# A change to a kernel

A Trainium2 kernel in Tile. Each change is traced through the code before it is run; then its result is given, and at the end why.

## The inputs

From the reference program:

~~~python
D_MODEL = 1024
BATCH = 1
SEQ = 1024
DEPTH = 1
D_MIX = D_MODEL
ATTN_HEADS = 8
ATTN_HEAD_DIM = 64
ATTN_WIDTH = ATTN_HEADS * ATTN_HEAD_DIM
MLSTM_HEADS = 4
MLSTM_HEAD_DIM = 128
MLSTM_WIDTH = MLSTM_HEADS * MLSTM_HEAD_DIM
DILATED_PATTERNS = ((128, 1), (512, 4), (2048, 16))
ATTN_BLOCK = 128
ROPE_THETA = 500000.0
ROPE_DIM = ATTN_HEAD_DIM // 4
CONV_WIDTH = 4
MLSTM_CHUNK = 64
D_FF = 4 * D_MODEL
PLE_DIM = 256
RMS_EPS = 1e-6
IN_PROJ_WIDTH = 3 * ATTN_WIDTH + 4 * MLSTM_WIDTH + 2 * MLSTM_HEADS
kernel_name = "hymba_dilated_attn_mlstm_block"
_first_inputs = setup_inputs
~~~

The reference program's inputs, by name, type and shape:

~~~text
x: float32 [1, 1024, 1024]
p: float32 [1, 1, 1024, 256]
norm_mix_g: float32 [1, 1024]
w_in: float32 [1, 1024, 3592]
conv_w: float32 [1, 4, 1024]
conv_b: float32 [1, 1024]
gate_b: float32 [1, 8]
mlstm_norm_g: float32 [1, 512]
w_out: float32 [1, 1024, 1024]
norm_mlp_g: float32 [1, 1024]
w_up: float32 [1, 1024, 4096]
w_down: float32 [1, 4096, 1024]
norm_ple_g: float32 [1, 1024]
w_ple_gate: float32 [1, 1024, 1024]
w_ple: float32 [1, 256, 1024]
final_norm_g: float32 [1024]
~~~

## The kernel

This version passes the check below. Parts that the changes do not touch are left out, as marked.

~~~python
import math
from contextlib import ExitStack
import numpy as np
import concourse.bass as bass
import concourse.tile as tile
from concourse import mybir
from concourse._compat import with_exitstack
F32 = mybir.dt.float32
F32R = mybir.dt.float32r
AF = mybir.ActivationFunctionType
ALU = mybir.AluOpType
PSUM = bass.MemoryType.PSUM
DRAM = bass.MemoryType.DRAM
P = 128
D = 1024
T = 1024
KT = D // P
CH = 512
NCH = T // CH
NB = T // P
AH, AHD = 8, 64
MH, MHD = 4, 128
FF = 4096
PLE = 256
EPS = 1e-6
THETA = 500000.0
PATTERNS = ((128, 1), (512, 4), (2048, 16))
LOW = -1.0e38
GC = 2 * MH
WT = 4 * (256 + GC)
C_GMIX, C_GMLP, C_GPLE, C_GFIN = 0, 8, 16, 24
C_CW = 32
C_CB = 64
C_MG = 72
C_GB = 76
NCOL = 80
@with_exitstack
def layer_kernel(ctx, tc, xT, wqk, wv, wvg, wmv, wmqk, wmo, wout, wup, wdown, wpg, wple, pT,
                 cols, cosT, sinT, biasT, identT, maskT, lastT, belowT, outT):
    nc = tc.nc
    V, S, G, PE = nc.vector, nc.scalar, nc.gpsimd, nc.tensor
    const = ctx.enter_context(tc.tile_pool(name="const", bufs=1))
    act = ctx.enter_context(tc.tile_pool(name="act", bufs=8))
    op = ctx.enter_context(tc.tile_pool(name="op", bufs=14))
    wp_scope = ExitStack()
    wp = wp_scope.enter_context(tc.tile_pool(name="wp", bufs=3))
    dram = ctx.enter_context(tc.tile_pool(name="dram", bufs=1, space=DRAM))
    def pair(name, dt=F32R):
        t = act.tile([P, 2, T], dt, name=name, tag="act")
        return t[:, 0], t[:, 1]
    def unit(name, dt=F32R):
        return op.tile([P, T], dt, name=name, tag="op")
    ident = const.tile([P, P], F32, name="ident")
    col = const.tile([P, NCOL], F32, name="col")
    nc.sync.dma_start(col, cols)
    ones = const.tile([P, 1], F32, name="ones")
    V.memset(ones, 1.0)
    mhalf = const.tile([P, NB], F32, name="mhalf")
    V.memset(mhalf, -0.5)
    def load_w(src, name, n=KT * P, eng=V, raw=None):
        if raw is None:
            raw = wp.tile([P, WT], F32, name=name + "_r", tag="wr", bufs=1)
        nc.sync.dma_start(raw[:, :n], src)
        hi = wp.tile([P, WT], F32R, name=name + "_h", tag="wh")
        lo = wp.tile([P, WT], F32R, name=name + "_l", tag="wl")
        S.copy(hi[:, :n], raw[:, :n])
        eng.tensor_tensor(lo[:, :n], raw[:, :n], hi.bitcast(F32)[:, :n], op=ALU.subtract)
        return hi, lo
    def split(hl, src, scale=None):
        hi, lo = hl
        if scale is None:
            S.copy(hi, src)
            V.tensor_tensor(lo, src, hi.bitcast(F32), op=ALU.subtract)
        else:
            S.activation(hi, src, AF.Copy, scale=scale)
            V.scalar_tensor_tensor(lo, src, scale, hi.bitcast(F32), op0=ALU.mult, op1=ALU.subtract)
        return hl
    def mm3(ps, wh, wl, xh, xl, start, stop, more=False):
        PE.matmul(ps, wh, xh, start=start, stop=False, skip_group_check=more)
        PE.matmul(ps, wh, xl, start=False, stop=False, skip_group_check=more)
        PE.matmul(ps, wl, xh, start=False, stop=stop, skip_group_check=more)
    def proj_chunk(pool, w, acts, evac, name, c, kt_w=P, m=P, off=0):
        wh, wl = w
        n = len(acts)
        ps = pool.tile([P, CH], F32, name=name, tag="mm")
        sl = c if isinstance(c, slice) else slice(c * CH, (c + 1) * CH)
        ps = ps[:, :sl.stop - sl.start]
        for k in range(n):
            o = off + k * kt_w
            mm3(ps[:m], wh[:, o:o + m], wl[:, o:o + m], acts[k][0][:, sl], acts[k][1][:, sl], k == 0, k == n - 1)
        evac(ps, c, sl)
    def proj(*args, **kw):
        for c in range(NCH):
            proj_chunk(*args, c=c, **kw)
    def col_sum(ps, src, off=0, start=True, stop=True, n=NB):
        for j in range(n):
            PE.matmul(ps[:, off + j:off + j + 1], src[:, j * P:(j + 1) * P], ones, start=start,
                      stop=stop and (start or j == n - 1))
    def bcast_rows(ps, c, n=NB):
        for j in range(n):
            PE.transpose(ps[:, j * P:(j + 1) * P], c[:, j:j + 1].to_broadcast([P, P]), ident)
    def rstd_cols(dst, ssum, tmp):
        V.tensor_scalar(tmp, ssum, 1.0 / D, EPS, op0=ALU.mult, op1=ALU.add)
        G.tensor_tensor(dst, tmp, mhalf, op=ALU.pow)
    mixd = dram.tile([4, P, T], F32, name="mixd")
    mixmd = dram.tile([MH - 1, P, T], F32, name="mixmd")
    qkd = dram.tile([2 * MH, P, T], F32, name="qkd")
    vd = dram.tile([2, P, NB, 256], F32, name="vd")
    KD = 6
    hd = dram.tile([KD, P, T], F32, name="hd")
    hs = dram.tile([KT, P, T], F32, name="hs")
    zd = dram.tile([FF // P // 2, P, 2, T], F32, name="zd")
    ed = dram.tile([KT // 2, P, 2, T], F32, name="ed")
    sgd = dram.tile([MH, P, T], F32, name="sgd")
    arow = dram.tile([MH, T // 256, 384], F32, name="arow")
    mix_scope = ExitStack()
    sm = mix_scope.enter_context(tc.tile_pool(name="sm", bufs=4))
    pmm = mix_scope.enter_context(tc.tile_pool(name="pmm", bufs=3, space=PSUM))
    at_scope = ExitStack()
    mp = at_scope.enter_context(tc.tile_pool(name="mp", bufs=2))
    pss = at_scope.enter_context(tc.tile_pool(name="pss", bufs=2, space=PSUM))
    pst = at_scope.enter_context(tc.tile_pool(name="pst", bufs=2, space=PSUM))
    psa = at_scope.enter_context(tc.tile_pool(name="psa", bufs=1, space=PSUM))
    rstdB = sm.tile([P, T], F32, name="rstdB", bufs=1)
    rcol = sm.tile([P, NB], F32, name="rcol", bufs=1)
    Bcol = sm.tile([P, NB, MH], F32, name="Bcol", bufs=1)
    gcol = sm.tile([P, NB, GC], F32, name="gcol", bufs=1)
    Wcol = sm.tile([P, NB, MH], F32, name="Wcol", bufs=1)
    dec = sm.tile([P, MH, NB], F32, name="dec", bufs=1)
    emm = sm.tile([P, NB, MH], F32, name="emm", bufs=1)
    ghalf = sm.tile([P, MH], F32, name="ghalf", bufs=1)
    def temp(name):
        return mp.tile([P, T], F32, name=name, tag="P", bufs=4)
    X = []
    w0 = []
    for i in range(2):
        raw = unit("wr", F32)
        w0.append([wp.tile([P, WT], F32R, name="wqk_" + t, tag="w" + t) for t in "hl"])
        for at in ((slice(0, 256), slice(256, T)) if i == 0 else (slice(0, T),)):
            nc.sync.dma_start(raw[:, at], wqk[4 * i, :, at])
            if i == 0 and at.start == 0:
                xr = unit("xr", F32)
                for c in range(NCH):
                    nc.sync.dma_start(xr[:, c * CH:(c + 1) * CH], xT[0, :, c * CH:(c + 1) * CH])
            S.copy(w0[i][0][:, at], raw[:, at])
            V.tensor_tensor(w0[i][1][:, at], raw[:, at], w0[i][0].bitcast(F32)[:, at], op=ALU.subtract)
            if i == 0 and at.start == 0:
                x0 = pair("x")
                for c in range(NCH):
                    sl = slice(c * CH, (c + 1) * CH)
                    split((x0[0][:, sl], x0[1][:, sl]), xr[:, sl], col[:, C_GMIX:C_GMIX + 1])
                X.append(x0)
    ssum = psa.tile([P, CH], F32, name="ssum", tag="a")
    acc = {}
    for k in range(KT):
        if k:
            xr = unit("xr", F32)
            nc.sync.dma_start(xr, xT[k])
            X.append(split(pair("x"), xr, col[:, C_GMIX + k:C_GMIX + k + 1]))
        S.activation(xr, xr, AF.Square)
        eng = G if k in (1, 3) else V
        if eng in acc:
            eng.tensor_tensor(acc[eng], acc[eng], xr, op=ALU.add)
        else:
            acc[eng] = xr
        if k == 5:
            V.tensor_tensor(acc[V], acc[V], acc[G], op=ALU.add)
    col_sum(ssum, acc[V])
    nc.sync.dma_start(ident, identT)
    rtmp = sm.tile([P, NB], F32, name="rtmp", bufs=1)
    rstd_cols(rcol, ssum[:, :NB], rtmp)
    for c in range(NCH):
        bps = pss.tile([P, CH], F32, name="bps", tag="s")
        bcast_rows(bps, rcol[:, c * NB // 2:(c + 1) * NB // 2], NB // 2)
        S.copy(rstdB[:, c * CH:(c + 1) * CH], bps)
    S.mul(ghalf, col[:, C_MG:C_MG + MH], 0.5)
    cosS = mp.tile([P, T], F32, name="cosS", bufs=1)
    sinS = mp.tile([P, T], F32, name="sinS", bufs=1)
    biasS = mp.tile([P, T], F32, name="biasS", bufs=1)
# ... lines 180 to 182 left out
    V.tensor_tensor(cosS, cosS, rstdB, op=ALU.mult)
    V.tensor_tensor(sinS, sinS, rstdB, op=ALU.mult)
    R = 32
    def gates():
        g0, g1, g2, g3 = [unit("g", F32) for _ in range(4)]
        gb = col[:, C_GB:C_GB + 1]
        fr, t1, m, A, ir = g1[:R], g2[:R], g2[:R], g3[:R], g0[:R]
        wide = g3[:, :NB * 2 * R].rearrange("p (b g r) -> p b g r", b=NB, g=GC)
        S.copy(wide, gcol.unsqueeze(3).to_broadcast([P, NB, GC, NB]))
        for c in range(NCH):
            sl = slice(c * CH, (c + 1) * CH)
            ps = pmm.tile([P, CH], F32, name="g", tag="mm")
# ... lines 195 to 198 left out
            S.activation(ir[:, sl], ps[:R], AF.Identity, bias=gb[:R])
        V.scalar_tensor_tensor(t1, fr, -1.0, fr, op0=ALU.mult, op1=ALU.max)
        S.activation(t1, t1, AF.Exp, scale=-1.0)
        S.activation(t1, t1, AF.Ln, bias=1.0)
        V.scalar_tensor_tensor(fr, fr, 0.0, t1, op0=ALU.min, op1=ALU.subtract)
        V.tensor_tensor_scan(m, fr, ir, 0.0, op0=ALU.add, op1=ALU.max)
        G.tensor_tensor(ir, ir, m, op=ALU.subtract)
        G.tensor_tensor(fr[:, 1:], fr[:, 1:], m[:, :T - 1], op=ALU.add)
        G.tensor_tensor(fr, fr, m, op=ALU.subtract)
        mk = unit("mk", F32)[:R]
        nc.sync.dma_start(mk, maskT)
        G.tensor_tensor(fr, fr, mk, op=ALU.mult)
        V.tensor_tensor_scan(A, mk, fr, 0.0, op0=ALU.mult, op1=ALU.add)
# ... lines 212 to 216 left out
        end = sm.tile([R, 1], F32, name="end", bufs=1)
        V.tensor_tensor_reduce(mk, mk, A, 1.0, 0.0, op0=ALU.mult, op1=ALU.add, accum_out=end)
        G.tensor_tensor(ir, ir, A, op=ALU.subtract)
        return ir, m, end
    def gate_cols(ir, m, end):
        bp = pmm.tile([P, CH], F32, name="bp", tag="mm")
        for kb in range(NB):
            PE.transpose(bp[:, kb * R:(kb + 1) * R], ir[:, kb * P:(kb + 1) * P], ident[:R, :R])
            PE.transpose(bp[:, 256 + kb * R:256 + (kb + 1) * R], m[:, kb * P:(kb + 1) * P], ident[:R, :R])
        for kb in range(NB):
            S.copy(Bcol[:, kb], bp[:, kb * R + kb:kb * R + R:NB])
        S.activation(emm, bp[:, 256:512].rearrange("p (b h k) -> p b h k", b=NB, h=MH)[:, :, :, 0],
                     AF.Exp, scale=-1.0)
        bp = pmm.tile([P, CH], F32, name="bp", tag="mm")
        PE.transpose(bp[:, :R], end.to_broadcast([R, P]), ident[:R, :R])
        S.copy(dec, bp[:, :R].rearrange("p (h k) -> p h k", h=MH))
        V.tensor_tensor(Wcol, Bcol, dec.rearrange("p h k -> p k h"), op=ALU.add)
# ... lines 234 to 236 left out
    def values(src, evac, name, cw=256, eng=G):
        w = [load_w(src[i], name, n=4 * cw, eng=eng) for i in range(2)]
        for tb in range(NB):
            ps = pmm.tile([P, CH], F32, name=name + "p", tag="mm")
            ts = slice(tb * P, (tb + 1) * P)
            for k in range(KT):
                wh, wl = w[k // 4]
                o = (k % 4) * cw
                mm3(ps[:, :cw], X[k][0][:, ts], X[k][1][:, ts], wh[:, o:o + cw], wl[:, o:o + cw],
                    k == 0, k == KT - 1)
            evac(ps, tb)
    def attn_values(hf):
        VV = [[unit("vv").rearrange("p (b c) -> p b c", c=256) for _ in range(2)] for _ in range(2)]
        def ev(ps, tb):
            r = rcol[:, tb:tb + 1]
            for i in range(2):
                src = ps[:, i * P:(i + 1) * P].rearrange("p (a c) -> p a c", a=2)
                vv = VV[i][tb // 4][:, tb % 4].rearrange("p (u c) -> p u c", c=64)
                hi, lo = vv[:, 0::3], vv[:, 1:3]
                S.activation(hi, src, AF.Copy, scale=r)
                V.scalar_tensor_tensor(lo, src, r, hi.bitcast(F32), op0=ALU.mult, op1=ALU.subtract)
            if hf:
                S.activation(gcol[:, tb], ps[:, 256:256 + GC], AF.Copy, scale=r)
# ... lines 260 to 264 left out
    def rope(ps, sl):
        q = mp.tile([P, CH], F32, name="q")
        sh = mp.tile([P, CH], F32, name="sh")
        V.stream_shuffle(sh, ps, [i ^ 8 if i < 16 else i for i in range(32)])
        V.tensor_tensor(q, ps, cosS[:, sl], op=ALU.mult)
        G.tensor_tensor(sh, sh, sinS[:, sl], op=ALU.mult)
        V.tensor_tensor(q, q, sh, op=ALU.add)
        return q
    KSC = -1.0 / math.sqrt(AHD)
    KM = 0.25 / math.sqrt(MHD)
    def project_qk(p, w=None):
        QS = [unit("qs") for _ in range(2)]
        KD = [unit("kd") for _ in range(2)]
        KL = unit("kl")
        def ev_q(ps, c, sl):
            q = rope(ps, sl)
            S.copy(QS[0][0:64, sl], q[0:64])
            S.copy(QS[1][64:128, sl], q[64:128])
            V.tensor_tensor(QS[0][64:128, sl], q[0:64], QS[0][0:64, sl].bitcast(F32), op=ALU.subtract)
            V.tensor_tensor(QS[1][0:64, sl], q[64:128], QS[1][64:128, sl].bitcast(F32), op=ALU.subtract)
        def ev_k(ps, c, sl):
            q = rope(ps, sl)
            for a in range(2):
                for b in range(2):
                    S.activation(KD[a][b * 64:(b + 1) * 64, sl], q[a * 64:(a + 1) * 64], AF.Copy, scale=KSC)
            for a in range(2):
                r = slice(a * 64, (a + 1) * 64)
                V.scalar_tensor_tensor(KL[r, sl], q[r], KSC, KD[a][r, sl].bitcast(F32),
                                       op0=ALU.mult, op1=ALU.subtract)
# ... lines 294 to 300 left out
            def keep(ps, c, sl):
                S.copy(r[:, sl], ps)
                rest.append((ev, r[:, sl], c, sl))
            proj(pmm, w[i], X, keep, "qk"[i])
        def finish():
            for ev, r, c, sl in rest:
                ev(r, c, sl)
        return (QS, KD, KL), finish
    def attention(p, VV, qk):
        QS, KD, KL = qk
        for a in range(2):
            hr = slice(a * 64, (a + 1) * 64)
            lr = slice((1 - a) * 64, (2 - a) * 64)
            for j in range(NB // 2):
                av = psa.tile([P, CH], F32, name="av", tag="a")
                probs = []
                for i in (2 * j, 2 * j + 1):
# ... lines 318 to 320 left out
                    mn = sm.tile([P, 2], F32, name="mn")
                    b0 = (NB - 1 - i) * P
                    for o in range(0, nk, CH):
                        n = min(CH, nk - o)
                        s = pss.tile([P, CH], F32, name="s", tag="s")
# ... lines 326 to 332 left out
                    den = sm.tile([P, 1], F32, name="den")
# ... lines 334 to 337 left out
                for s2 in range(j + 1):
                    part = [(u, i) for u in range(2) for i in range(2) if s2 < j or u <= i]
                    tp = pst.tile([P, CH], F32, name="tp", tag="t")
# ... lines 341 to 344 left out
                    ph = mp.tile([P, CH], F32R, name="ph", tag="ph")
                    pl = mp.tile([P, CH], F32R, name="pl", tag="pl")
# ... lines 347 to 353 left out
                o = mp.tile([P, 256], F32, name="o")
# ... lines 355 to 358 left out
    def mvalues(hf, stage):
        st = {}
        def ev(ps, tb):
            if tb % 2 == 0:
                st[0] = stage("v")[:, :CH].rearrange("p (b c) -> p b c", b=2)
            S.activation(st[0][:, tb % 2], ps[:, :256], AF.Copy, scale=rcol[:, tb:tb + 1])
            if tb % 2:
                nc.sync.dma_start(vd[hf, :, tb - 1:tb + 1], st[0])
        values(wmv[hf], ev, "mv")
    def conv_silu(ct, stage):
        w = lambda j: col[:, C_CW + ct * 4 + j:C_CW + ct * 4 + j + 1]
        prev = []
        def ev(ps, c, sl):
            x, y = stage("cx"), stage("cy")[:, :CH]
            V.tensor_tensor(x[:, 3:], ps, rstdB[:, sl], op=ALU.mult)
            if c == 0:
                V.memset(x[:, :3], 0.0)
                prev.append(x)
            else:
                V.tensor_copy(x[:, :3], prev[0][:, CH:])
            V.tensor_scalar(y, x[:, 3:], w(3), col[:, C_CB + ct:C_CB + ct + 1], op0=ALU.mult, op1=ALU.add)
            for j in (2, 1, 0):
                V.scalar_tensor_tensor(y, x[:, j:j + CH], w(j), y, op0=ALU.mult, op1=ALU.add)
            t = x[:, :CH]
            S.activation(t, y, AF.Tanh, scale=0.5)
            V.scalar_tensor_tensor(y, t, 1.0, y, op0=ALU.add, op1=ALU.mult)
            nc.sync.dma_start(qkd[ct, :, sl], y)
        proj(pmm, load_w(wmqk[ct], "wm", eng=G), X, ev, "m")
    def out_gate(h, stage):
        def ev(ps, c, sl):
            sg = stage("sg")[:, :CH]
            V.tensor_tensor(sg, ps, rstdB[:, sl], op=ALU.mult)
            S.activation(sg, sg, AF.Tanh, scale=0.5)
            V.tensor_scalar(sg, sg, 1.0, ghalf[:, h:h + 1], op0=ALU.add, op1=ALU.mult)
            nc.sync.dma_start(sgd[h, :, sl], sg)
        proj(pmm, load_w(wmo[h], "wo", eng=G), X, ev, "mo")
    def stage(name):
        return mp.tile([P, CH + 3], F32, name=name, tag="stage", bufs=3)
    qk, finish = project_qk(0, w0)
    VV = attn_values(0)
# ... lines 399 to 403 left out
    VV = attn_values(1)
# ... lines 405 to 419 left out
    psst = mix_scope.enter_context(tc.tile_pool(name="psst", bufs=2, space=PSUM, reuse_waits="tile"))
    psn = mix_scope.enter_context(tc.tile_pool(name="psn", bufs=2, space=PSUM, reuse_waits="tile"))
    psf = mix_scope.enter_context(tc.tile_pool(name="psf", bufs=1, space=PSUM, reuse_waits="tile"))
    below = sm.tile([P, P], F32, name="below", bufs=1)
    nc.sync.dma_start(below, belowT)
    sp = mix_scope.enter_context(tc.tile_pool(name="sp", bufs=4, reuse_waits="tile"))
    cp = mix_scope.enter_context(tc.tile_pool(name="cp", bufs=2, reuse_waits="tile"))
    L = 2 * P
    NS = T // L - 1
    def half(name, bufs=2):
        return cp.tile([P, CH], F32, name=name, bufs=bufs)
    def stage(name):
        return sp.tile([P, CH + 3], F32, name=name, tag="stage")
    def raw(src):
        r = unit("r", F32)
        nc.sync.dma_start(r, src)
        return r
    def load_pair(src, name):
        hl = pair(name)
        for c in range(NCH):
            sl = slice(c * CH, (c + 1) * CH)
            r = stage("in")[:, :CH]
            nc.sync.dma_start(r, src[:, sl])
            split((hl[0][:, sl], hl[1][:, sl]), r)
        return hl
    def head(h):
        r = raw(qkd[h])
        q = split((unit("mq"), unit("mq")), r)
        qw = cp.tile([P, NS, L], F32, name="qw")
        nc.sync.dma_start(qw, arow[h:h + 1, 1:, :L].to_broadcast([P, NS, L]))
        S.activation(qw, qw, AF.Exp)
        V.tensor_tensor(qw, qw, r[:, L:].rearrange("p (j l) -> p j l", l=L), op=ALU.mult)
        qx = []
        for j in range(NS):
            qx.append(split([cp.tile([P, L], F32R, name=n, bufs=4) for n in ("qwh", "qwl")], qw[:, j]))
        r = raw(qkd[MH + h])
        k = split((unit("mk"), unit("mk")), r, KM)
        kw = unit("kw", F32).rearrange("p (b c) -> p b c", c=P)
        for j in range(NS):
            kt = psst.tile([P, CH], F32, name="kt", tag="st")
# ... lines 460 to 462 left out
            V.tensor_tensor(kw[:, b:b + 2], kt[:, :L].rearrange("p (b c) -> p b c", c=P),
                            Wcol[:, b:b + 2, h:h + 1].to_broadcast([P, 2, P]), op=ALU.mult)
        vv = (unit("mv"), unit("mv"))
        vr = cp.tile([P, NB, P + 1], F32, name="vr", bufs=1)
        nc.sync.dma_start(vr[:, :, :P], vd[h // 2, :, :, (h % 2) * P:(h % 2 + 1) * P])
        V.memset(vr[:, :, P:], 1.0)
        split([v.rearrange("p (b c) -> p b c", c=P) for v in vv], vr[:, :, :P])
        st = cp.tile([P, NS, P + 1], F32, name="state")
        sx = []
        for j in range(NS):
            u = psst.tile([P, CH], F32, name="upd", tag="st")
            for b in (2 * j, 2 * j + 1):
                PE.matmul(u[:, :P + 1], kw[:, b], vr[:, b], start=b == 2 * j, stop=b != 2 * j)
            if j == 0:
                S.copy(st[:, j], u[:, :P + 1])
            else:
                V.scalar_tensor_tensor(st[:, j], st[:, j - 1], dec[:, h, 2 * j:2 * j + 1], u[:, :P + 1],
                                       op0=ALU.mult, op1=ALU.add)
            sx.append(split([cp.tile([P, P], F32R, name=n, bufs=4) for n in ("sth", "stl")], st[:, j, :P]))
        return q, k, vv, qw, qx, st, sx
    def mlstm(h, c, ops, out):
        q, k, v, qw, qx, st, sx = ops
        num = psn.tile([P, CH], F32, name="num", tag="n")
        w2 = cp.tile([P, 2, L + P], F32, name="w")
        nc.sync.dma_start(w2, arow[h:h + 1, 2 * c:2 * c + 2].to_broadcast([P, 2, L + P]))
        diag = w2.rearrange("p i (b s) -> p i b s", s=P)[:, :, 0::2]
        G.tensor_tensor(diag, diag, below.unsqueeze(1).unsqueeze(1).to_broadcast([P, 2, 2, P]), op=ALU.add)
        for i in range(2):
            for u in range(2):
# ... lines 492 to 494 left out
        for i in range(2):
# ... lines 496 to 499 left out
            sc = psst.tile([P, CH], F32, name="sc", tag="st")
# ... lines 501 to 505 left out
            ph = cp.tile([P, L + P], F32R, name="mph")
            pl = cp.tile([P, L + P], F32R, name="mpl")
            split((ph, pl), w)
            if j:
                mm3(num[:, o:o + L], *sx[j - 1], *qx[j - 1], True, False)
# ... lines 511 to 513 left out
                    j == 0 and at == 0, at > 0)
            G.tensor_tensor(w[:, P:L], w[:, P:L], w[:, L:], op=ALU.add)
            if j:
                V.scalar_tensor_tensor(w[:, :L], qw[:, j - 1], st[:, j - 1, P:P + 1], w[:, :L],
                                       op0=ALU.mult, op1=ALU.add)
        cl = slice(c * CH, (c + 1) * CH)
        sg = half("sgl")
        nc.sync.dma_start(sg, sgd[h, :, cl])
        sq = half("sq", 1)
        S.activation(sq, num, AF.Square)
        V.tensor_tensor(sg, sg, num, op=ALU.mult)
        nt = CH // P
        fb = psf.tile([P, CH], F32, name="cs", tag="f")
        col_sum(fb, sq, 0, n=nt)
        for i in range(2):
            col_sum(fb, w2[:, i], nt + 2 * i, n=2)
        c2 = sm.tile([P, 2 * nt], F32, name="c2", bufs=2)
        V.tensor_copy(c2, fb[:, :2 * nt])
        n2, dn = c2[:, :nt], c2[:, nt:]
        V.scalar_tensor_tensor(dn, dn, -1.0, dn, op0=ALU.mult, op1=ALU.max)
        V.tensor_tensor(dn, dn, emm[:, c * nt:(c + 1) * nt, h], op=ALU.max)
        V.tensor_tensor(dn, dn, dn, op=ALU.mult)
        V.tensor_scalar(n2, n2, 1.0 / MHD, None, op0=ALU.mult)
        V.scalar_tensor_tensor(n2, dn, EPS, n2, op0=ALU.mult, op1=ALU.add)
        V.tensor_scalar(n2, n2, 1e-37, None, op0=ALU.max)
        fcol = sm.tile([P, nt], F32, name="fcol", bufs=2)
        G.tensor_tensor(fcol, n2, mhalf[:, :nt], op=ALU.pow)
        fb = psf.tile([P, CH], F32, name="fb", tag="f")
        bcast_rows(fb, fcol, nt)
        V.tensor_tensor(sg, sg, fb, op=ALU.mult)
        if out is None:
            nc.sync.dma_start(mixmd[h, :, cl], sg)
        else:
            split((out[0][:, cl], out[1][:, cl]), sg)
    def out_first(k):
        if k >= KD:
            h[k] = unit("h", F32)
            nc.sync.dma_start(h[k], xT[k])
        def ev(ps, c, sl):
            if k >= KD:
                V.tensor_tensor(h[k][:, sl], h[k][:, sl], ps, op=ALU.add)
                return
            t = stage("t")[:, :CH]
            nc.sync.dma_start(t, xT[k, :, sl])
            V.tensor_tensor(t, t, ps, op=ALU.add)
            nc.sync.dma_start(hd[k, :, sl], t)
        proj(pmm, load_w(wout[k, :, :NF * P], "wo", NF * P), mixf, ev, "o")
    NF = 4
    h = {}
    late = []
    for i in range(MH):
# ... lines 565 to 572 left out
        if i == MH - 1:
            late.append(pair("mixm"))
            mixf = [load_pair(mixd[p], "mixa") for p in range(4)]
        for c in range(NCH):
            mlstm(i, c, ops, late[0] if late else None)
    for k in range(KT):
        out_first(k)
        if k in (2, 4, 5):
            late.insert(-1, load_pair(mixmd[len(late) - 1], "mixm"))
    def add_to(k):
        def ev(ps, c, sl):
            V.tensor_tensor(h[k][:, sl], h[k][:, sl], ps, op=ALU.add)
        return ev
    mix_scope.close()
    wp_scope.close()
    with ExitStack() as tail:
        zp = tail.enter_context(tc.tile_pool(name="zp", bufs=2, reuse_waits="tile"))
        wta, wtb, wtc = [tail.enter_context(tc.tile_pool(name="wt" + n, bufs=2, reuse_waits="tile"))
                         for n in "abc"]
        pmm = tail.enter_context(tc.tile_pool(name="pmm2", bufs=8, space=PSUM, reuse_waits="tile"))
        def ztile(name, dt=F32):
            return zp.tile([P, 2, T], dt, name=name, tag="z", bufs=3)
        def small(name):
            return zp.tile([P, CH], F32, name=name, tag="t", bufs=6)
        def acc_tile(name):
            return pmm.tile([P, CH], F32, name=name, tag="mm")
        def wtile(name, n, tag):
            pool = wta if tag == "wa" else wtb
            return [pool.tile([P, n, L], F32R, name=name + i, tag=tag + i) for i in "hl"]
        def load_t(src, name, n=KT * P, hl=None):
            raw = wtc.tile([P, 8 * L], F32, name=name + "_r", tag="wc")
            nc.sync.dma_start(raw[:, :n], src)
            hl = hl or [t.rearrange("p a b -> p (a b)") for t in wtile(name, 4, "wb")]
            return split([t[:, :n] for t in hl], raw[:, :n])
        OPS = ("b11", "t1", "t2", "b22", "t3", "b21", "t4")
        WI = dict(b11=0, t1=1, t2=2, b21=3, t4=4, t3=5, b22=6)
        BANK = dict(b11="x", t1="z", t2="x", b22="z", t3="x", b21="y", t4="x")
        def load_blocks(src, name):
            raw = wtc.tile([P, 8, L], F32, name=name + "_r", tag="wc", bufs=2)
            nc.sync.dma_start(raw[:, :4], src)
            G.tensor_tensor(raw[:, 4:7:2], raw[:, 2:3].to_broadcast([P, 2, L]), raw[:, 1:4:2], op=ALU.subtract)
            G.tensor_tensor(raw[:, 5], raw[:, 3], raw[:, 4], op=ALU.subtract)
            G.tensor_tensor(raw[:, 7], raw[:, 0], raw[:, 5], op=ALU.subtract)
            wa = split(wtile(name, 3, "wa"), raw[:, 3:6])
            wb = wtile(name, 4, "wb")
            split([t.rearrange("p (a b) l -> p a (b l)", b=2) for t in wb],
                  raw.rearrange("p (a b) l -> p a (b l)", b=2)[:, 0::3])
            return wa, wb
        def products(w, x, evac, name):
            bank = {}
            n = len(w)
            for key in OPS:
                b = BANK[key]
                fresh = b not in bank
                if fresh:
                    bank[b] = acc_tile(name)
                for i in range(n):
                    for u in range(2):
                        j = WI[key]
                        wh, wl = [t[:, j - 3 * (j >= 3), u * P:(u + 1) * P] for t in w[i][j >= 3]]
                        xs = slice(u * CH, (u + 1) * CH)
                        xh, xl = x[i][key]
                        mm3(bank[b], wh, wl, xh[:, xs], xl[:, xs],
                            fresh and i == 0 and u == 0, i == n - 1 and u == 1, not fresh)
                evac(key, bank[b])
        def operands(src, new, temp):
            ts = {k: temp("t") for k in ("t1", "t3", "t2", "t4")}
            c0, c1 = slice(0, CH), slice(CH, T)
            for key, i0, s0, i1, s1, o in (("t1", 0, c1, 0, c0, ALU.subtract), ("t2", 1, c1, "t1", None, ALU.add),
                                           ("t3", 0, c1, 1, c1, ALU.add), ("t4", 1, c0, "t2", None, ALU.subtract)):
                for u in range(2):
                    us = slice(u * CH, (u + 1) * CH)
                    in1 = ts[i1][:, us] if s1 is None else src[u][i1][:, s1]
                    G.tensor_tensor(ts[key][:, us], src[u][i0][:, s0], in1, op=o)
            x = {}
            for key in OPS:
                hl = x[key] = new()
                if key in ts:
                    split(hl, ts[key])
                    continue
                i, at = dict(b11=(0, c0), b21=(1, c0), b22=(1, c1))[key]
                for u in range(2):
                    us = slice(u * CH, (u + 1) * CH)
                    split((hl[0][:, us], hl[1][:, us]), src[u][i][:, at])
            return x
        def ssq(state, src, eng=V):
            if state is None:
                state = act.tile([P, 2, T], F32, name="state", tag="act")
                S.activation(state[:, 0], src, AF.Square)
                return state
            sq = ztile("sq")[:, 0]
            S.activation(sq, src, AF.Square)
            eng.tensor_tensor(state[:, 0], state[:, 0], sq, op=ALU.add)
            return state
        def rstd_rows(state):
            rB = state[:, 1]
            cs = acc_tile("cs2")
            col_sum(cs, state[:, 0])
            a = zp.tile([P, NB], F32, name="ra", tag="ra")
            b = zp.tile([P, NB], F32, name="rb", tag="rb")
            rstd_cols(b, cs[:, :NB], a)
            for c in range(NCH):
                bp = acc_tile("bp2")
                bcast_rows(bp, b[:, c * NB // 2:(c + 1) * NB // 2], NB // 2)
                S.copy(rB[:, c * CH:(c + 1) * CH], bp)
            return rB
        state = None
        for k in range(KT):
            w = load_t(wout[k, :, NF * P:], "wo", (KT - NF) * P)
            if k < KD:
                h[k] = unit("h", F32)
                nc.sync.dma_start(h[k], hd[k])
            proj(pmm, w, late, add_to(k), "o")
            nc.sync.dma_start(hs[k], h[k])
            state = ssq(state, h[k])
        pr = ztile("pr")
        nc.sync.dma_start(pr, pT.rearrange("k p t -> p k t"))
        pp = [split(pair("pp"), pr[:, k]) for k in range(PLE // P)]
        wpl = [load_t(wple[k], "wpl") for k in range(2)]
        rB = rstd_rows(state)
        for k2 in range(KT // 2):
            e = ztile("emb")
            for i in range(2):
                k = 2 * k2 + i
                def ev(ps, c, sl):
                    S.copy(e[:, i, sl], ps)
                proj(pmm, wpl[k // 4], pp, ev, "pl", off=(k % 4) * 2 * P)
            nc.sync.dma_start(ed[k2], e)
        for k in range(KT):
            V.scalar_tensor_tensor(h[k], h[k], col[:, C_GMLP + k:C_GMLP + k + 1], rB, op0=ALU.mult, op1=ALU.mult)
        count = [0]
        def operand():
            count[0] += 1
            return pair("x") if count[0] <= 8 else (unit("x"), unit("x"))
        X = []
        for i in range(2):
            X.append(operands([(h[4 * i], h[4 * i + 1]), (h[4 * i + 2], h[4 * i + 3])], operand,
                              lambda n: unit(n, F32)))
        for f in range(FF // P // 2):
            z = ztile("zz")
            tmp = {}
            def ev(key, ps):
                if key in ("b11", "t1", "t2"):
                    tmp[key] = small("tmp")
                    S.copy(tmp[key], ps)
                elif key == "t4":
                    S.activation(z[:, 1, :CH], ps, AF.Relu)
                else:
                    i, c, t = dict(b22=(0, 1, "t2"), t3=(1, 1, "t1"), b21=(0, 0, "b11"))[key]
                    V.tensor_tensor(z[:, i, c * CH:(c + 1) * CH], tmp[t], ps, op=ALU.add)
            products([load_blocks(wup[f, i], "wu") for i in range(2)], X, ev, "u")
            V.scalar_tensor_tensor(z, z, 0.0, z, op0=ALU.max, op1=ALU.mult)
            nc.sync.dma_start(zd[f], z)
        NG = FF // P // 4
        state, hp = None, []
        count[0] = 0
        def operand():
            count[0] += 1
            return pair("y") if count[0] % 9 else (unit("y"), unit("y"))
        for g in range(NG):
            src = []
            for u in range(2):
                z = ztile("zr")
                nc.sync.dma_start(z, zd[2 * g + u])
                src.append((z[:, 0], z[:, 1]))
            Y = operands(src, operand, lambda n: unit(n, F32))
            if g == 0:
                h = [unit("h", F32) for _ in range(KT)]
                for k in range(KT):
                    nc.sync.dma_start(h[k], hs[k])
            for o in range(KT // 2):
                def ev(key, ps):
                    i, c = dict(b11=(0, 0), t1=(1, 1), t2=(0, 1), b22=(0, 1), t3=(1, 1), b21=(0, 0), t4=(1, 0))[key]
                    to = h[2 * o + i][:, c * CH:(c + 1) * CH]
                    V.tensor_tensor(to, to, ps, op=ALU.add)
                products([load_blocks(wdown[g, o], "wd")], [Y], ev, "d")
                if g == NG - 1:
                    for k in (2 * o, 2 * o + 1):
                        state = ssq(state, h[k], G if o < 3 else V)
                        hp.append(split((unit("hp"), unit("hp")) if k in (2, 3) else pair("hp"),
                                        h[k], col[:, C_GPLE + k:C_GPLE + k + 1]))
        rB = rstd_rows(state)
        emb = {}
        fin = []
        def embed(w, k, sl):
            n = sl.stop - sl.start
            def ev(ps, c, sl):
                ga = small("ga")[:, :n]
                V.tensor_tensor(ga, ps, rB[:, sl], op=ALU.mult)
                S.activation(ga, ga, AF.Tanh, scale=0.5)
                V.scalar_tensor_tensor(ga, ga, 1.0, emb[k][:, sl], op0=ALU.add, op1=ALU.mult)
                V.scalar_tensor_tensor(h[k][:, sl], ga, 0.5, h[k][:, sl], op0=ALU.mult, op1=ALU.add)
            proj_chunk(pmm, w, hp, ev, "pg", sl)
            if k == 0:
                if not fin:
                    fin.append(unit("fin", F32))
                S.activation(fin[0][:, sl], h[k][:, sl], AF.Square)
            else:
                sq = small("sq3")[:, :n]
                S.activation(sq, h[k][:, sl], AF.Square)
                V.tensor_tensor(fin[0][:, sl], fin[0][:, sl], sq, op=ALU.add)
        def final(sl):
            n = sl.stop - sl.start
            nt = n // P
            cs = acc_tile("cs3")
            col_sum(cs, fin[0][:, sl], n=nt)
            a = zp.tile([P, nt], F32, name="ra3", tag="ra")
            b = zp.tile([P, nt], F32, name="rb3", tag="rb")
            V.tensor_scalar(a, cs[:, :nt], 1.0 / D, EPS, op0=ALU.mult, op1=ALU.add)
            G.tensor_tensor(b, a, mhalf[:, :nt], op=ALU.pow)
            bp = acc_tile("bp3")
            bcast_rows(bp, b, nt)
            for k in range(KT):
                if k % 4 == 0:
                    o4 = ztile("out").rearrange("p a (b t) -> p (a b) t", b=2)
                o = o4[:, k % 4, :n]
                V.scalar_tensor_tensor(o, h[k][:, sl], col[:, C_GFIN + k:C_GFIN + k + 1], bp[:, :n],
                                       op0=ALU.mult, op1=ALU.mult)
                nc.sync.dma_start(outT[k, :, sl], o)
        LATE = 3
        ws = {}
        def fetch(k):
            if k % 2 == 0:
                e = ztile("e")
                nc.sync.dma_start(e, ed[k // 2])
                emb[k], emb[k + 1] = e[:, 0], e[:, 1]
            ws[k] = load_t(wpg[k], "wpg", hl=pair("wpg") if k == KT - 1 else None)
        for k in range(KT - LATE):
            fetch(k)
            for c in range(NCH):
                embed(ws[k], k, slice(c * CH, (c + 1) * CH))
        for k in range(KT - LATE, KT):
            fetch(k)
        before = None
        for sl in (slice(0, CH), slice(CH, CH + 256), slice(CH + 256, T)):
            for k in range(KT - LATE, KT):
                embed(ws[k], k, sl)
            if before is not None:
                final(before)
            before = sl
        final(before)
def _tables():
    half = AHD // 4 // 2
    inv = np.power(np.float32(THETA), -np.arange(half, dtype=np.float32) / np.float32(half))
    ang = (np.arange(T, dtype=np.float32)[:, None] * inv[None]).astype(np.float32)
    c, s = np.cos(ang).T, np.sin(ang).T
    cosT = np.ones((P, T), np.float32)
    sinT = np.zeros((P, T), np.float32)
    for a in (0, 64):
        cosT[a:a + half], cosT[a + half:a + 2 * half] = c, c
        sinT[a:a + half], sinT[a + half:a + 2 * half] = -s, s
    dist = np.arange(P)[:, None] + (NB - 1) * P - np.arange(T)[None]
    mult = np.zeros(dist.shape)
    for w, d in PATTERNS:
# ... lines 827 to 829 left out
    bias = -bias
    mask = (np.arange(T)[None] >= (np.arange(32) % NB)[:, None] * P).astype(np.float32)
    last = (np.arange(T)[None] == (np.arange(32) % NB // 2)[:, None] * 2 * P + 2 * P - 1).astype(np.float32)
    return cosT, sinT, bias.astype(np.float32), np.eye(P, dtype=np.float32), mask, last
def kernel(**inputs):
# ... lines 835 to 837 left out
    def tiles(w):
        k, n = w.shape
        return w.reshape(k // P, P, n // P, P).transpose(2, 1, 0, 3).reshape(n // P, P, k)
    def vtiles(w):
        return w.reshape(2, 4, P, 2, 256).transpose(3, 0, 2, 1, 4).reshape(2, 2, P, T)
    def vec(v):
        return v.reshape(-1, P).T
# ... lines 845 to 872 left out
    args = [nc.dram_tensor(n, v.shape, mybir.dt.from_np(v.dtype), kind="ExternalInput").ap()
            for n, v in arrays.items()]
    args.append(nc.dram_tensor("outT", (KT, P, T), F32, kind="ExternalOutput").ap())
# ... lines 876 to 881 left out
~~~

## The check

Each version is built for the chip and then run in the instruction-level simulator with its race detector on. The run must end, and the outputs must be finite and agree with the reference within bounds. A version can fail by a data race, a semaphore race, a deadlock, NaN or inf, wrong values, a read of memory that it has not written, or a refusal by the build. The simulator fills memory that was never written with NaN and refuses most reads of bytes that still belong to an earlier tile. Tile gives a tile its slot at its first write; tiles of one tag take their slots in the order in which the code first writes them, while other ready work may be reordered; a deadlock over slots is found when the kernel is built.

## Change 1, to the kernel above

~~~diff
--- before.py
+++ after.py
@@ -57,6 +57,10 @@
     V.memset(ones, 1.0)
     mhalf = const.tile([P, NB], F32, name="mhalf")
     V.memset(mhalf, -0.5)
+    half = const.tile([P, NB], F32, name="half")
+    V.memset(half, 0.5)
+    scol = const.tile([P, NB], F32, name="scol")
+    srec = const.tile([P, NB], F32, name="srec")
     def load_w(src, name, n=KT * P, eng=V, raw=None):
         if raw is None:
             raw = wp.tile([P, WT], F32, name=name + "_r", tag="wr", bufs=1)
@@ -79,10 +83,10 @@
         PE.matmul(ps, wh, xh, start=start, stop=False, skip_group_check=more)
         PE.matmul(ps, wh, xl, start=False, stop=False, skip_group_check=more)
         PE.matmul(ps, wl, xh, start=False, stop=stop, skip_group_check=more)
-    def proj_chunk(pool, w, acts, evac, name, c, kt_w=P, m=P, off=0):
+    def proj_chunk(pool, w, acts, evac, name, c, kt_w=P, m=P, off=0, **bufs):
         wh, wl = w
         n = len(acts)
-        ps = pool.tile([P, CH], F32, name=name, tag="mm")
+        ps = pool.tile([P, CH], F32, name=name, tag="mm", **bufs)
         sl = c if isinstance(c, slice) else slice(c * CH, (c + 1) * CH)
         ps = ps[:, :sl.stop - sl.start]
         for k in range(n):
@@ -169,6 +173,9 @@
     nc.sync.dma_start(ident, identT)
     rtmp = sm.tile([P, NB], F32, name="rtmp", bufs=1)
     rstd_cols(rcol, ssum[:, :NB], rtmp)
+    V.tensor_scalar(scol, ssum[:, :NB], 1.0 / D, 1.0, op0=ALU.mult, op1=ALU.add)
+    G.tensor_tensor(srec, scol, half, op=ALU.pow)
+    G.tensor_tensor(scol, scol, mhalf, op=ALU.pow)
     for c in range(NCH):
         bps = pss.tile([P, CH], F32, name="bps", tag="s")
         bcast_rows(bps, rcol[:, c * NB // 2:(c + 1) * NB // 2], NB // 2)
@@ -426,7 +433,7 @@
     cp = mix_scope.enter_context(tc.tile_pool(name="cp", bufs=2, reuse_waits="tile"))
     L = 2 * P
     NS = T // L - 1
-    def half(name, bufs=2):
+    def chunk(name, bufs=2):
         return cp.tile([P, CH], F32, name=name, bufs=bufs)
     def stage(name):
         return sp.tile([P, CH + 3], F32, name=name, tag="stage")
@@ -517,9 +524,9 @@
                 V.scalar_tensor_tensor(w[:, :L], qw[:, j - 1], st[:, j - 1, P:P + 1], w[:, :L],
                                        op0=ALU.mult, op1=ALU.add)
         cl = slice(c * CH, (c + 1) * CH)
-        sg = half("sgl")
+        sg = chunk("sgl")
         nc.sync.dma_start(sg, sgd[h, :, cl])
-        sq = half("sq", 1)
+        sq = chunk("sq", 1)
         S.activation(sq, num, AF.Square)
         V.tensor_tensor(sg, sg, num, op=ALU.mult)
         nt = CH // P
@@ -589,13 +596,13 @@
         zp = tail.enter_context(tc.tile_pool(name="zp", bufs=2, reuse_waits="tile"))
         wta, wtb, wtc = [tail.enter_context(tc.tile_pool(name="wt" + n, bufs=2, reuse_waits="tile"))
                          for n in "abc"]
-        pmm = tail.enter_context(tc.tile_pool(name="pmm2", bufs=8, space=PSUM, reuse_waits="tile"))
+        pmm = tail.enter_context(tc.tile_pool(name="pmm2", bufs=6, space=PSUM, reuse_waits="tile"))
         def ztile(name, dt=F32):
             return zp.tile([P, 2, T], dt, name=name, tag="z", bufs=3)
         def small(name):
             return zp.tile([P, CH], F32, name=name, tag="t", bufs=6)
-        def acc_tile(name):
-            return pmm.tile([P, CH], F32, name=name, tag="mm")
+        def acc_tile(name, tag="mm"):
+            return pmm.tile([P, CH], F32, name=name, tag=tag, bufs=6 if tag == "mm" else 2)
         def wtile(name, n, tag):
             pool = wta if tag == "wa" else wtb
             return [pool.tile([P, n, L], F32R, name=name + i, tag=tag + i) for i in "hl"]
@@ -655,28 +662,39 @@
                     us = slice(u * CH, (u + 1) * CH)
                     split((hl[0][:, us], hl[1][:, us]), src[u][i][:, at])
             return x
-        def ssq(state, src, eng=V):
-            if state is None:
-                state = act.tile([P, 2, T], F32, name="state", tag="act")
-                S.activation(state[:, 0], src, AF.Square)
-                return state
+        def ssq(state, src, first, eng=V):
+            if first:
+                S.activation(state, src, AF.Square)
+                return
             sq = ztile("sq")[:, 0]
             S.activation(sq, src, AF.Square)
-            eng.tensor_tensor(state[:, 0], state[:, 0], sq, op=ALU.add)
-            return state
-        def rstd_rows(state):
-            rB = state[:, 1]
-            cs = acc_tile("cs2")
-            col_sum(cs, state[:, 0])
+            eng.tensor_tensor(state, state, sq, op=ALU.add)
+        def rows(dst, c):
+            for j in range(NCH):
+                bp = acc_tile("bp2", "x")
+                bcast_rows(bp, c[:, j * NB // 2:(j + 1) * NB // 2], NB // 2)
+                S.copy(dst[:, j * CH:(j + 1) * CH], bp)
+        def rstd_rows(state, times=None):
+            cs = acc_tile("cs2", "x")
+            col_sum(cs, state)
             a = zp.tile([P, NB], F32, name="ra", tag="ra")
             b = zp.tile([P, NB], F32, name="rb", tag="rb")
             rstd_cols(b, cs[:, :NB], a)
-            for c in range(NCH):
-                bp = acc_tile("bp2")
-                bcast_rows(bp, b[:, c * NB // 2:(c + 1) * NB // 2], NB // 2)
-                S.copy(rB[:, c * CH:(c + 1) * CH], bp)
-            return rB
-        state = None
+            if times is not None:
+                G.tensor_tensor(b, b, times, op=ALU.mult)
+            dst = zp.tile([P, T], F32, name="rB", tag="rB", bufs=1)
+            rows(dst, b)
+            return dst
+        pr = ztile("pr")
+        nc.sync.dma_start(pr, pT.rearrange("k p t -> p k t"))
+        pp = [split(pair("pp"), pr[:, k]) for k in range(PLE // P)]
+        state, scale = pair("state", F32)
+        rows(scale, scol)
+        count = [0]
+        def operand():
+            count[0] += 1
+            return pair("x") if count[0] <= 8 else (unit("x"), unit("x"))
+        X = []
         for k in range(KT):
             w = load_t(wout[k, :, NF * P:], "wo", (KT - NF) * P)
             if k < KD:
@@ -684,12 +702,12 @@
                 nc.sync.dma_start(h[k], hd[k])
             proj(pmm, w, late, add_to(k), "o")
             nc.sync.dma_start(hs[k], h[k])
-            state = ssq(state, h[k])
-        pr = ztile("pr")
-        nc.sync.dma_start(pr, pT.rearrange("k p t -> p k t"))
-        pp = [split(pair("pp"), pr[:, k]) for k in range(PLE // P)]
+            ssq(state, h[k], k == 0)
+            V.scalar_tensor_tensor(h[k], h[k], col[:, C_GMLP + k:C_GMLP + k + 1], scale, op0=ALU.mult, op1=ALU.mult)
+            if k % 4 == 3:
+                X.append(operands([(h[k - 3], h[k - 2]), (h[k - 1], h[k])], operand, lambda n: unit(n, F32)))
         wpl = [load_t(wple[k], "wpl") for k in range(2)]
-        rB = rstd_rows(state)
+        rB = rstd_rows(state, srec)
         for k2 in range(KT // 2):
             e = ztile("emb")
             for i in range(2):
@@ -698,16 +716,6 @@
                     S.copy(e[:, i, sl], ps)
                 proj(pmm, wpl[k // 4], pp, ev, "pl", off=(k % 4) * 2 * P)
             nc.sync.dma_start(ed[k2], e)
-        for k in range(KT):
-            V.scalar_tensor_tensor(h[k], h[k], col[:, C_GMLP + k:C_GMLP + k + 1], rB, op0=ALU.mult, op1=ALU.mult)
-        count = [0]
-        def operand():
-            count[0] += 1
-            return pair("x") if count[0] <= 8 else (unit("x"), unit("x"))
-        X = []
-        for i in range(2):
-            X.append(operands([(h[4 * i], h[4 * i + 1]), (h[4 * i + 2], h[4 * i + 3])], operand,
-                              lambda n: unit(n, F32)))
         for f in range(FF // P // 2):
             z = ztile("zz")
             tmp = {}
@@ -716,15 +724,16 @@
                     tmp[key] = small("tmp")
                     S.copy(tmp[key], ps)
                 elif key == "t4":
-                    S.activation(z[:, 1, :CH], ps, AF.Relu)
+                    S.copy(z[:, 1, :CH], ps)
                 else:
                     i, c, t = dict(b22=(0, 1, "t2"), t3=(1, 1, "t1"), b21=(0, 0, "b11"))[key]
                     V.tensor_tensor(z[:, i, c * CH:(c + 1) * CH], tmp[t], ps, op=ALU.add)
             products([load_blocks(wup[f, i], "wu") for i in range(2)], X, ev, "u")
-            V.scalar_tensor_tensor(z, z, 0.0, z, op0=ALU.max, op1=ALU.mult)
+            V.scalar_tensor_tensor(z, z, 0.0, rB.unsqueeze(1).to_broadcast([P, 2, T]), op0=ALU.max, op1=ALU.mult)
+            S.activation(z, z, AF.Square)
             nc.sync.dma_start(zd[f], z)
         NG = FF // P // 4
-        state, hp = None, []
+        hp = []
         count[0] = 0
         def operand():
             count[0] += 1
@@ -748,7 +757,9 @@
                 products([load_blocks(wdown[g, o], "wd")], [Y], ev, "d")
                 if g == NG - 1:
                     for k in (2 * o, 2 * o + 1):
-                        state = ssq(state, h[k], G if o < 3 else V)
+                        if k == 0:
+                            state = pair("state", F32)[0]
+                        ssq(state, h[k], k == 0, G if o < 3 else V)
                         hp.append(split((unit("hp"), unit("hp")) if k in (2, 3) else pair("hp"),
                                         h[k], col[:, C_GPLE + k:C_GPLE + k + 1]))
         rB = rstd_rows(state)
@@ -774,13 +785,13 @@
         def final(sl):
             n = sl.stop - sl.start
             nt = n // P
-            cs = acc_tile("cs3")
+            cs = acc_tile("cs3", "x")
             col_sum(cs, fin[0][:, sl], n=nt)
             a = zp.tile([P, nt], F32, name="ra3", tag="ra")
             b = zp.tile([P, nt], F32, name="rb3", tag="rb")
             V.tensor_scalar(a, cs[:, :nt], 1.0 / D, EPS, op0=ALU.mult, op1=ALU.add)
             G.tensor_tensor(b, a, mhalf[:, :nt], op=ALU.pow)
-            bp = acc_tile("bp3")
+            bp = acc_tile("bp3", "x")
             bcast_rows(bp, b, nt)
             for k in range(KT):
                 if k % 4 == 0:
~~~

### Trace

1. The hunks, in the diff's order.
- `const` gains `half`, `scol`, `srec`, each [P, 8] F32.
- `proj_chunk` takes `**bufs` and hands it to `pool.tile`.
- After `rstd_cols(rcol, ...)`, one V op and two G `pow` ops fill `scol` and `srec` from `ssum`.
- The helper `half` becomes `chunk`, with two calls.
- `pmm2` goes from 8 to 6 buffers; `acc_tile` gets a tag, "mm" with 6 or "x" with 2.
- `ssq` takes `first`; `rows` is new; `rstd_rows` uses tag "x", multiplies by `times` and writes a new `zp` tile "rB" of [P, T].
- `pr`, `pp`, `state, scale`, and `operand` move before the `wout` loop. Scaling moves into it for every k, and `operands` at k = 3 and 7.
- The ReLU square is now max, times `rB`, then Square.
- The late `state` comes from `pair`; `final` uses tag "x".

2. Names. `half` is now a tile. The visible callers, `half("sgl")` and `half("sq", 1)`, are renamed; `_tables` has its own local `half`. Parts of `mlstm`, `head` and `attention` are left out, so nothing is claimed of them. `half` and `mhalf` are filled by `V.memset` before either `pow` reads them.

3. New column math. `scol` becomes ms+1 on V, with one PSUM input. Then G writes `srec = scol^0.5`, and `scol = scol^-0.5` in place. Both G operands are in SBUF; the Trainium skill's PSUM page bars only PSUM operands from that engine. Does the in-place `pow` overwrite before `srec` is computed? `srec` reads `scol` earlier in code, and Tile tracks that WAR. The base is at least 1, so no NaN.

4. Algebra. Let a be the up projection of h*g. X now carries scale s = (ms+1)^-0.5, so PSUM gives a*s. `rB` = r * srec = r/s, with r the new RMS factor. Thus max(a*s, 0) * r/s = max(a*r, 0), and Square gives the old result. For t4, `AF.Relu` became `S.copy`, and the later `op0=ALU.max` covers all four quarters. `rB.unsqueeze(1).to_broadcast([P, 2, T])` matches z's [P, 2, T]. The closing line is `S.activation(z, z, AF.Square)`, before `dma_start(zd[f], z)`.

5. Are the saved values still the unscaled ones? `nc.sync.dma_start(hs[k], h[k])` and `ssq` precede the in-place scaling of `h[k]`, and Tile orders the overwrite after those reads. `hs` is reloaded unscaled at g = 0. `scale` is written in full by `rows(scale, scol)`: two passes, columns 0..511 from `scol[:, 0:4]` and 512..1023 from `scol[:, 4:8]`. `state` is written at k = 0 with `first` true.

6. PSUM. Tag "mm" has 6 and "x" has 2, one bank each, so 8 of 8. `proj_chunk` passes no bufs, so it takes the pool's 6, the same number. Products hold three accumulators at a time. `rows` uses two "x" tiles; then `cs2`, then two more, each released by its reader. No nested hold above 2.

7. SBUF in the tail, bytes per partition: act 8*8192 = 65536; op 14*4096 = 57344; z 3*8192 = 24576; t 6*2048 = 12288; rB 4096; wta 2*2*3072 = 12288; wtb 2*2*4096 = 16384; wtc 2*8192 = 16384. Sum 208896. const is 512+320+32*5 = 992; ra and rb are 128. Total 210016, against about 208 KiB. It fits.

8. SBUF in the attention phase, as far as visible: act+op 122880; wp 7*4224 = 29568; mp 16384+12288+8192+8192+2048+6240 = 53344; sm 5888; const 992. Total 212672, against about 212,800, so little more than 100 bytes remain before unseen small tiles. The change adds 96. The mLSTM phase comes to about 211776. The unseen lines of `attention` could hold small `sm` tiles; the visible sum does not exceed the limit.

9. act slots in the tail (8). At its start `late` has 4 and `mixf` 4. `mixf` is released after the last `out_first`. `pp` takes 2 and `state` 1, so 7 are live. At k = 3 `operands` wants 7 pairs while `late` is still read for k = 4..7. Is this a cycle? x0 takes the one free slot and x1 waits for `late`. `late` needs the projections of k = 4..7, which need wc and wb tiles, "mm" banks, `h[4]`, `h[5]` and z slots; none of these is an act tile or reads x. No first write of tag "act" stands between x1 and the end of `late`. The work is ready and may be scheduled past the blocked writes.

10. op slots during that wait (14): h6, h7, h0..h3 make 6, the four `t` temps 10, h4 and h5 12. Both loads get slots. The second temps (k = 7) get two, and two more as h0 and h2 are released, whose last reads (the t1 and t3 sums and the b11 split into x0) wait for no further x pair. After k = 7 `late` frees 4, so x0..x4 are placed. x5 and x6 need two more.

11. Do those two come free without x? `state` and `scale` share a tile, last read by the k = 7 scaling and by `col_sum` in `rstd_rows`. Neither needs x. `pp` is freed by the `emb` projections, which use `wpl` (wb, 2 live of 2), "mm" and z. Those tags have earlier users that all finish without x; `zz` and `load_blocks` come later in code. So 3 slots free and the total is 8 x pairs (`count[0] <= 8`). Had `pp` stood after x in the tag order the answer would differ, but its first write precedes x0.

12. Second `operands`: pair 8 for b11, then 6 operands as 12 units. Live are h4..h7 and 4 temps, 8 in all; t1, t2 and b22 take 6, reaching 14. The t1 and t2 temps are free after their splits and the t4 sum, giving t3 its 2. The t3 temp, h4 and h6 then free room for b21, whose split frees h5 and h7 for t4. It closes.

13. Late part. `state = pair("state", F32)[0]` at k = 0 of the last g stands at the place where `ssq` formerly allocated. The second `rB` (bufs=1) waits for the last read of the first at f = 15, which does not need the second. `final` reads `ra` and `rb` as before.

14. Weighing. No value fault and no visible space overflow is found. The riskiest access is the x1 first write at k = 3, which waits on a `late` pair read later in code; it closes because `proj(pmm, w, late, add_to(k), "o")` for k = 4..7 needs nothing from x. The remaining doubts are that reliance on reordering and the narrow space in the attention phase. The forecast is a pass.

Verdict before the run: it passes the check (chance of passing: 77 in 100).

### Result

The version passed the check.

## Why change 1 passed

A near version deadlocked:

~~~text
DeadlockException: Deadlock detected!
Tile wuh_6901 (needed by I-6903, InstTensorCopy from kernel.py::76) is waiting for a slot of tag 'wah' of pool 'wta' (bufs=2); all of that tag's slots are held by wuh_6774, wuh_6787.
Tile x_6561 (needed by I-6562, InstTensorCopy from kernel.py::76) is waiting for a slot of tag 'act' of pool 'act' (bufs=8); all of that tag's slots are held by state_6224, x_6362, x_6367, x_6370, x_6373, x_6378, x_6381, x_6386.
Tile wuh_6905 (needed by I-6907, InstTensorCopy from kernel.py::76) is waiting for a slot of tag 'wbh' of pool 'wtb' (bufs=2); all of that tag's slots are held by wuh_6778, wuh_6791.
[cut]
~~~

From that version to this one (the hunks that bear on the fault; 5 others are left out):

~~~diff
--- before.py
+++ after.py
@@ -663,13 +663,11 @@
                     split((hl[0][:, us], hl[1][:, us]), src[u][i][:, at])
             return x
-        def ssq(state, src, eng=V):
-            if state is None:
-                state = act.tile([P, 2, T], F32, name="state", tag="act")
-                S.activation(state[:, 0], src, AF.Square)
-                return state
+        def ssq(state, src, first, eng=V):
+            if first:
+                S.activation(state, src, AF.Square)
+                return
             sq = ztile("sq")[:, 0]
             S.activation(sq, src, AF.Square)
-            eng.tensor_tensor(state[:, 0], state[:, 0], sq, op=ALU.add)
-            return state
+            eng.tensor_tensor(state, state, sq, op=ALU.add)
         def rows(dst, c):
             for j in range(NCH):
@@ -685,10 +683,11 @@
             if times is not None:
                 G.tensor_tensor(b, b, times, op=ALU.mult)
-            rows(state[:, 1], b)
-            return state[:, 1]
+            dst = zp.tile([P, T], F32, name="rB", tag="rB", bufs=1)
+            rows(dst, b)
+            return dst
         pr = ztile("pr")
         nc.sync.dma_start(pr, pT.rearrange("k p t -> p k t"))
         pp = [split(pair("pp"), pr[:, k]) for k in range(PLE // P)]
-        scale = act.tile([P, T], F32, name="scale", tag="act")
+        state, scale = pair("state", F32)
         rows(scale, scol)
         count = [0]
~~~

The `act` pool has 8 slots, and the up projection needs 8 `x` pairs at once (`return pair("x") if count[0] <= 8`), so no other `act` tile may live on into it.

In the near version `state` was its own `act` tile, and `rstd_rows` returned `state[:, 1]` as `rB`. The new ReLU step on `z` reads `rB` for every f. The slot was therefore held until that read of the last f, while the products need all of `X`. That makes 1 + 8 = 9 slots.

The message shows this: `x_6561`, the eighth pair, waits while `state_6224` and seven `x` tiles hold the tag. The waits of `wuh_6901` and `wuh_6905` follow: both slots of their tags hold earlier weights, likely of products waiting for that pair.

This version writes `dst = zp.tile([P, T], F32, name="rB", tag="rB", bufs=1)`. `state, scale = pair("state", F32)` puts the two short-lived halves in one slot, last read by `col_sum(cs, state)` and the scaling at k = 7. Neither needs an `x` pair, so the slot frees: `late` leaves 4, `pp` 2, `state` 1, and with the one free slot that is 8.

The deciding rule is the task's slot rule with the pool sizes in the code; the message confirms it.

On a chip. No chip run of this version is shown, and a pass in the simulator leaves that open.

The trace in hindsight. The forecast was right. Step 11 decided it: `state` and `scale` share a tile whose last reads need no `x`, so 5 + 3 = 8 pairs are placed. Step 7 had counted `rB` as its own 4096 bytes, but step 11 does not name that separate tile as what ends the `state` lifetime.

Step 14 ranks the `x1` write at k = 3 as riskiest. The near version got seven `x` tiles placed and stopped at the eighth, so the tighter place was the one in step 11.

The sums recount: 210016, 212672 and 211776 bytes against about 208 KiB. One sentence of step 9 is false: first writes of tag "act" do stand between `x1` and the end of `late`, namely those of x2 to x6 in the same `operands` call. The conclusion holds, because the projections of k = 4..7 need none of them. 

Steps 2 and 8 left doubts on left-out lines; the pass settles the name `half` and the SBUF space. It also settles the scheduling past blocked writes in steps 9 to 12.

To carry over. When a change makes a later loop read a value that shares a slot with a short-lived accumulator, count that pool's slots at the loop's start with that tile still live, against all the operands that the loop needs at once.
